# A change to a kernel

A Trainium2 kernel in raw Bass. Each change is traced through the code before it is run; then its result is given, and at the end why.

## The inputs

From the reference program:

~~~python
D_MODEL = 1024
BATCH = 1
SEQ = 256
DEPTH = 1
MLA_HEADS = 8
MLA_NOPE = 64
MLA_ROPE = 32
MLA_QK = MLA_NOPE + MLA_ROPE
MLA_V = 64
MLA_W = MLA_HEADS * MLA_V
MLA_Q_RANK = 256
MLA_KV_RANK = 128
ROPE_THETA = 10000.0
Q_BLOCK = 128
RWKV_HEADS = 8
RWKV_N = 64
RWKV_W = RWKV_HEADS * RWKV_N
DECAY_LORA = 64
AAA_LORA = 64
GATE_LORA = 128
MIX_W = MLA_W + RWKV_W
MLA_IN = MLA_Q_RANK + MLA_KV_RANK + MLA_ROPE
RWKV_IN = 3 * RWKV_W + DECAY_LORA + AAA_LORA + GATE_LORA
IN_W = MLA_IN + RWKV_IN
N_GROUPS = 4
EXPERTS_PER_GROUP = 8
N_EXPERTS = N_GROUPS * EXPERTS_PER_GROUP
TOP_K = 2
D_EXPERT = 256
NORM_EPS = 1e-6
LNX_EPS = 64e-5
DEPTH_2 = 2
D_PLE = 256
D_POOL = 512
D_CONV = D_MODEL - D_POOL
POOL_WINDOWS = (2, 4, 8, 16)
N_POOL_GROUPS = len(POOL_WINDOWS)
POOL_GROUP_DIM = D_POOL // N_POOL_GROUPS
CONV_WIDTH = 31
D_IN_PROJ = D_POOL + 2 * D_CONV
D_FF_DENSE = 2816
N_EXPERTS_2 = 8
D_FF_EXPERT = 3584
N_DENSE = (DEPTH_2 + 1) // 2
N_MOE = DEPTH_2 // 2
LN_EPS = 1e-5
def setup_inputs(seed=0):
    out = dict(first_inputs(seed))
    for name, value in second_inputs(seed + 1).items():
        if name != "x":
            out[name + "_2"] = value
    return out
def setup_inputs(seed=0):
    import zlib
    import numpy as np
    out = dict(_drawn_inputs(seed))
    spreads = {}
    factors = {'g_cq': 39.512,
     'rw_k_k': 44.671,
     'rw_k_a': 3.895,
     'rw_lnx_g': 7.944,
     'rw_lnx_b': 34.814,
     'b_group': 39.959,
     'b_expert': 22.173,
     'pool_scale_2': 5.848,
     'conv_b_2': 6.229,
     'conv_ln_g_2': 21.887,
     'conv_ln_b_2': 24.998,
     'g_kn': 16.512,
     'g_ckv': 3.293,
     'g_qn': 3.153,
     'g_mla_out': 6.902,
     'g_ffn': 4.526}
    for name, (base, spread) in spreads.items():
        noise = np.random.default_rng([zlib.crc32(name.encode()), seed]).standard_normal(out[name].shape)
        drawn = base * np.exp(spread * noise) if base else spread * noise
        out[name] = __import__('jax').numpy.asarray(drawn.astype(out[name].dtype))
    for name, factor in factors.items():
        out[name] = (out[name] * factor).astype(out[name].dtype)
    return out
~~~

## The kernel

This version passes the check below. Parts that the changes do not touch are left out, as marked.

~~~python
from contextlib import ExitStack
import numpy as np
import concourse.bass as bass
from concourse import mybir
F32 = mybir.dt.float32
I32 = mybir.dt.int32
U32 = mybir.dt.uint32
ALU = mybir.AluOpType
ACT = mybir.ActivationFunctionType
AX_X = mybir.AxisListType.X
RMAX = bass.bass_isa.ReduceOp.max
P = 128
D = 1024
S = 256
TT = S // P
KD = D // P
# ... lines 17 to 33 left out
IN_W = C_W + NF * P
# ... lines 35 to 60 left out
RUN_F = 1792
RUN_PIECE = RUN_F
RUN_BLOCK = RUN_F // 4
RUN_C = RUN_F // P
RUN_PLACES = 18
RING_RUNS = 16
# ... lines 67 to 70 left out
        self.sem = sem
        self.value = {name: n + 1 for n, name in enumerate(names)}
        self.raised = 0
    def raise_by(self, instruction, name):
        self.raised += 1
        assert self.value[name] == self.raised, (name, self.raised)
        instruction.then_inc(self.sem, 1)
# ... lines 78 to 82 left out
        for at, i in enumerate((1, 2, 3, 7, 6, 4, 5)):
# ... lines 84 to 113 left out
STEPS = {
# ... lines 115 to 161 left out
    "block2_pe": [
        "xT mix 0 0", "xT mix 0 2", "xT mix 0 1", "xT mix 0 3", "taps 0", "conv in 0 0", "conv in 0 1", "conv in 0 2",
        "conv 3 0", "pool 0", "conv sum 0", "conv squares 0", "mix 0", "xT ffn 0 0", "xT ffn 0 1", "xT ffn 0 2",
        "xT ffn 0 3", "pT 0", "xT ple 0 0", "xT ple 0 1",
# ... lines 166 to 172 stand in the diff
        "gate 0 3", "pool in 0", "conv 3 0", "squares 0", "conv std 0", "silu 0", "conv out 0", "ln1 std 0 0",
        "xT ffn 0 0", "xT ffn 0 1", "ln1 std 0 1", "xT ffn 0 2", "xT ffn 0 3", "pT 0", "ln2 std 0 0", "xT ple 0 0", "xT ple 0 1", "ln2 std 0 1", "xT ple 0 2", "xT ple 0 3", "ple gate 0 0 0",
        "ple gate 0 0 1", "ple gate 0 1 0", "ple gate 0 1 1", "xT mix 1 0", "xT mix 1 1", "xT mix 1 2", "xT mix 1 3", "gate 1 0", "gate 1 1", "gate 1 2",
# ... lines 176 to 190 stand in the diff
    "dense_dve": dense_dve_steps(),
}
def build(nc, x, positions, g_mix, w_in, g_cq, w_uq, g_ckv, w_uk, w_uv, g_qn, g_kn, g_mla_out, rw_mu, rw_w0, rw_w2,
# ... lines 194 to 197 left out
    with ExitStack() as ctx:
        def sb(name, shape, dtype=F32):
            return ctx.enter_context(nc.sbuf_tensor(name, shape, dtype))
        def sem(name):
            return ctx.enter_context(nc.semaphore(name))
        def steps(name):
            return Steps(sem(name), STEPS[name])
        ring = sb("ring", [P, PLACES * PLACE])
        x_sb = sb("x_sb", [P, TT, D])
        xn = sb("xn", [P, TT, D])
        xT = sb("xT", [P, KD, S])
# ... lines 209 to 212 left out
        before = sb("before", [P, P])
# ... lines 214 to 225 left out
        ps = ctx.enter_context(nc.psum_tensor("ps", [P, 8, 512], F32))
# ... lines 227 to 250 left out
        w_in_sb = cut(ring, 0, KD, IN_W)
# ... lines 252 to 309 left out
        ss_mla, sd_mla, rd_mla = tiny(2), tiny(2), tiny(2)
# ... lines 311 to 317 stand in the diff
        consts = steps("consts")
# ... lines 319 to 328 left out
        x_ga, x_sc, x_scT = cut(work, 0, TT, 2, P), cut(work, 512, TT, 2, P), cut(work, 1024, 2, TT, P)
        x_mid = [cut(work, 1536 + 1792 * i, 1792) for i in range(3)]
        x_y = [cut(work, 6912 + D * i, D) for i in range(2)]
# ... lines 332 to 344 left out
        diffs, w2 = rt(2, 5), rt(2, 2)
        gp = rt(2)
        comb8, mask8 = rt(2, 8), rt(2, 8)
        comb, mask, slot = rt(2, E1), rt(2, E1), rt(2, E1)
        over, over8 = rt(1), rt(8)
# ... lines 350 to 375 left out
        lnp = cut(work, 10040, 4, D)
# ... lines 377 to 383 left out
        gate_s = cut(work, 0, TT, D)
# ... lines 385 to 398 left out
        stats = cut(small, 300, TT, 2, 6)
        mv = cut(small, 324, TT, 2)
        rstd = cut(small, 328, TT)
        ld_rtr, ld_conv, ld_pool, ld_lnp, ld_p = sem("ld_rtr"), sem("ld_conv"), sem("ld_pool"), sem("ld_lnp"), sem("ld_p")
        m1 = {k: steps(f"moe1_{k}") for k in ("pe", "act", "dve")}
        piece1 = [sem(f"piece1_{i}") for i in range(HALVES)]
        ahead1 = [sem(f"ahead1_{i}") for i in range(AHEAD)]
        used1 = sem("used1")
        q_sel, q_gath, q_xg, q_scT, q_silu, q_hid, q_hT, q_hTs, q_yg, q_scat, q_add, q_turn = (
            sem("q_" + n) for n in ("sel", "gathered", "xg", "scT", "silu", "hidden", "hT", "hTs", "yg", "scattered", "added",
                                    "turned"))
        landed = [sem(f"landed_{n}") for n in range(PLACES)]
        used = sem("used")
        bl = {k: steps(f"block2_{k}") for k in ("pe", "act", "dve")}
        dn = {k: steps(f"dense_{k}") for k in ("pe", "act", "dve")}
        e_sel, e_gath, e_xg, e_scT, e_turn, e_silu, e_hid, e_hT, e_hTs, e_yg, e_scat, e_add = (
            sem("e_" + n) for n in ("sel", "gathered", "xg", "scT", "turned", "silu", "hidden", "hT", "hTs", "yg", "scattered", "added"))
# ... lines 416 to 422 stand in the diff
        last_cut = [sem(f"last_cut_{n}") for n in range(2)]
        more_done1, more_done2, more_added1 = sem("more_done1"), sem("more_done2"), sem("more_added1")
# ... lines 425 to 431 stand in the diff
            return (4, 6, 2, 4, 5, 2, 7)[i]
# ... lines 433 to 444 left out
        DOWN = [4] * 5 + [2]
# ... lines 446 to 479 left out
        MIX = [("conv", 0), ("conv", 1), ("in", 0), ("pw", 0), ("out", 0), ("out", 1)]
# ... lines 481 to 487 left out
        MOE0 = MIX1 + len(MIX)
        def read(n):
            return used, n + 1
        def read_moe(what, u):
            return MOE0 + N_EATEN - E2 * len(MOE) + MOE.index((what, u)) + 1
        RUNS = ((0,), (1, 2), (3,), (4, 5), (6, 7))
        TEAMS = ((0, 1), (2, 3), (4,))
        RANKS = (0, 3, 4, 1, 5, 6, 2, 7)
        CAPS = (CAP2, SMALL, SMALL, CAP2, SMALL, SMALL, 96, 32)
# ... lines 497 to 502 stand in the diff
            for m in RUNS[r]:
                out.append((m, at, CAPS[m]))
# ... lines 505 to 530 left out
        EATEN = pieces_in_order()
        EATEN_AT = {v: i for i, v in enumerate(EATEN)}
# ... lines 533 to 545 left out
        EARLY_PAIR = tuple((m, "w1", 0, 6) for m in RUNS[1])
        SENT = [PAIRS_FIRST[i] for i in FIRST_SENT] + [EARLY_PAIR]
# ... lines 548 to 558 stand in the diff
        for i, pair in enumerate(SENT):
            old = (None, None)
            if pair == EARLY_PAIR:
# ... lines 562 to 564 left out
            else:
                old = next(p for p in to_reuse if reuses(PLACE_OF[p[0]], pair))
                to_reuse.remove(old)
                at = PLACE_OF[old[0]]
            for h, v in enumerate(pair):
                PLACE_OF[v] = at + h
# ... lines 571 to 577 stand in the diff
        PLE_PIECES = [v for v in EATEN if PLACE_OF[v] < RING_RUNS and last_in[PLACE_OF[v]] == v][:2 + KD]
        def run_place(i, n=1):
            if i < RING_RUNS:
                return cut(ring, RUN_PIECE * i, n * RUN_PIECE)
            if i >= SPARE_RUN:
                return (x_y_flat[:, 0:RUN_PIECE], x_flat[:, 0:RUN_PIECE], x_mid[1], x_mid[2])[i - SPARE_RUN]
            return cut(lnp.rearrange("p n d -> p (n d)"), RUN_PIECE * (i - RING_RUNS), n * RUN_PIECE)
        def ple_chunk(i):
            return run_place(PLACE_OF[PLE_PIECES[i]])[:, 0:D]
# ... lines 587 to 597 left out
        def piece_landed(v):
            return run_landed[LANDED[v][0]], LANDED[v][1]
        def eaten(r, what, u):
            return used, MOE0 + EATEN_AT[RUNS[r][-1], what, u, KD - 1] + 1
# ... lines 602 to 605 left out
        def fourth(r, u, b):
            return 4 * RUN_AT[r, u] + b + 1
# ... lines 608 to 641 left out
        def _(sp):
            for t in range(TT):
# ... lines 644 to 650 stand in the diff
            wo_rows = w_o[0].rearrange("(k p) n -> p k n", p=P)
            sp.wait_ge(*pe_f("feat 5"))
# ... lines 653 to 722 left out
            def piece(n, src, slot_free=True):
# ... lines 724 to 729 left out
                dst = place(n)
                dst = dst[:, 0:int(np.prod(src.shape[1:]))]
                if len(src.shape) == 3:
                    dst = dst.rearrange("p (a b) -> p a b", a=src.shape[1])
# ... lines 734 to 758 left out
            def ple_pieces(l, n0):
                w_g = ple_gate_w_2[l].rearrange("(k p) n -> p k n", p=P)
# ... lines 761 to 775 left out
            def expert_piece(n, at, what, u):
                dst = place(n)
                if what == "w2":
                    src = exp_w2_2[0][at, u * 512:(u + 1) * 512, :].rearrange("a (j p c) n -> p (a j) (c n)", j=2, p=P)
                    dst = dst.rearrange("p (j n) -> p j n", j=2)
                else:
                    src = (exp_w1_2 if what == "w1" else exp_w3_2)[0][at]
                    src = src.rearrange("a (k p) f -> p (a k) f", p=P)[:, :, u * 512:(u + 1) * 512]
                    dst = chunked(dst, 512)
                sp.dma_start(dst, src).then_inc(landed[(n + 1) % PLACES], 16)
            def ranked(at):
                return bass.ds(sp.value_load(at, min_val=0, max_val=E2 - 1), 1)
            def run_rows_piece(v, at):
# ... lines 789 to 791 left out
                sp.dma_start(run_place(PLACE_OF[v]), src[:, k, u * RUN_F:(u + 1) * RUN_F]).then_inc(piece_landed(v)[0], 16)
            def run_down_pair(pair, at):
                m, what, u, a = pair[0]
                src = exp_w2_2[0][at, u * RUN_F:(u + 1) * RUN_F, :].rearrange("a (p c) n -> p (a c n)", p=P)
                for v in pair:
                    sp.wait_ge(*run_free(v))
                sp.dma_start(run_place(PLACE_OF[pair[0]], 2), src[:, RUN_PIECE * a:RUN_PIECE * (a + 2)]).then_inc(
                    piece_landed(pair[0])[0], 16)
# ... lines 800 to 814 stand in the diff
                        last_pieces(which)
                elif pair[0][1] == "w2":
                    run_down_pair(pair, which[pair[0][0]])
# ... lines 818 to 822 left out
            sp.wait_ge(*bl["dve"]("over"))
            for team in TEAMS:
                members = [m for r in team for m in RUNS[r]]
                which = {0: slice(0, 1)} if 0 in members else {}
# ... lines 827 to 834 left out
            with sp.If(extra2 > 0):
                sp.wait_ge(used, MOE0 + N_EATEN)
                with sp.Fori(E2, E2 + EXTRA) as e:
                    at = ranked(order_i[0:1, bass.ds(e - E2, 1)])
                    for i, (what, u) in enumerate(MOE):
                        n = MOE0 + i
                        sp.wait_ge(used, e * len(MOE) + (n - PLACES + 1 + N_EATEN - E2 * len(MOE)))
                        expert_piece(n, at, what, u)
                sp.wait_ge(more_done2, 1)
            w_g = ple_gate_w_2[1].rearrange("(k p) n -> p k n", p=P)
            w_p = ple_w_2[1].rearrange("(k p) n -> p k n", p=P)
            for i, v in enumerate(PLE_PIECES):
                sp.wait_ge(used, MOE0 + EATEN_AT[v] + 1)
# ... lines 848 to 860 stand in the diff
            def link(ins):
                count[0] += 1
                ins.then_inc(pool_step, 1)
                pool.wait_ge(pool_step, count[0])
# ... lines 865 to 966 left out
        def _(act):
            count = [0]
            def link(ins):
                count[0] += 1
                ins.then_inc(act_step, 1)
                act.wait_ge(act_step, count[0])
# ... lines 973 to 1059 left out
            def sigmoids(to, bank, rows_of, name):
                act.wait_ge(*pe_f(f"low rank {name}"))
                for j in range(J):
                    b = ROWS[rows_of] + j
                    ins = act.activation(to[:, j, :], ps[:, bank + j // 2, (j % 2) * S:(j % 2 + 1) * S], ACT.Sigmoid,
                                         bias=cols[:, b:b + 1])
# ... lines 1066 to 1180 left out
            def mixer_act(l):
# ... lines 1182 to 1211 left out
                for t in range(TT):
                    act.wait_ge(*bd(f"ln1 var {l} {t}"))
# ... lines 1214 to 1216 left out
            def last_tail_act():
                for t in range(TT):
                    act.wait_ge(*bd(f"ln2 var 1 {t}"))
                    ba.raise_by(act.activation(rstd[:, t:t + 1], rstd[:, t:t + 1], ACT.Sqrt), f"ln2 std 1 {t}")
                    for g in range(2):
# ... lines 1222 to 1232 stand in the diff
                    ba.raise_by(act.activation(rstd[:, t:t + 1], rstd[:, t:t + 1], ACT.Sqrt), f"ln2 std 0 {t}")
                    for g in range(2):
                        turned_half("ple 0", 2 * t + g, 6 + g)
                for t in range(TT):
                    for n in range(2):
                        act.wait_ge(*(read(PLE0 + 2) if (t, n) == (1, 1) else bp(f"ple gate 0 {t} {n}")))
# ... lines 1239 to 1260 left out
            act.wait_ge(*bd("diffs"))
            ba.raise_by(act.activation(diffs, diffs, ACT.Exp), "exp")
            def team_act(g):
                team, last = TEAMS[g], g == len(TEAMS) - 1
                for u in range(NU):
# ... lines 1266 to 1271 stand in the diff
                        for b in range(4):
# ... lines 1273 to 1288 stand in the diff
                it = e + E2
                for u in range(UNITS):
                    b = u % 2
                    act.wait_ge(used, it * len(MOE) + read_moe("w1", u))
# ... lines 1293 to 1295 left out
                    if u == 2:
                        act.wait_ge(e_turn, e + 1)
                        act.activation(sc_T, ps[:, 6, 0:2 * P].rearrange("p (t n) -> p t n", t=TT), ACT.Copy).then_inc(e_scT, 1)
                act.wait_ge(used, it * len(MOE) + read_moe("w2", UNITS - 1))
                act.activation(yg.rearrange("p (b n) -> p b n", b=2), ps[:, 4:6, :], ACT.Copy).then_inc(e_yg, 1)
# ... lines 1301 to 1308 left out
        def _(pe):
# ... lines 1310 to 1322 left out
            def early_features(k):
                for i in range(EARLY):
                    for u in range(2):
                        f0 = C_W + (2 * i + u) * P
                        ins = mm(ps[:, 4 + 2 * i + u, 0:S], w_in_sb[:, k, f0:f0 + P], xT[:, k, :], start=(k == 0), stop=(k == KD - 1))
# ... lines 1328 to 1334 stand in the diff
                    if k == KD - 1:
# ... lines 1336 to 1782 left out
            def mixer_pe(l, n0):
# ... lines 1784 to 1869 left out
                ins.then_inc(used, 1)
# ... lines 1871 to 1873 left out
                for t in range(TT):
# ... lines 1875 to 1878 left out
                    else:
                        ins.then_inc(used, 2)
            def last_ple_pe():
# ... lines 1882 to 1901 stand in the diff
                pe.wait_ge(*ba("pT 0"))
                pe.wait_ge(*dd("u4 w2"))
                for t in range(TT):
                    for n in range(2):
                        for k in range(2):
                            ins = mm(ps[:, 2 * t + n, :], pT_last[:, k, t * P:(t + 1) * P], wp[:, k, n * 512:(n + 1) * 512],
                                     start=(k == 0), stop=(k == 1))
                            if (t, n, k) == (0, 0, 0):
                                ins.then_inc(used, 1)
                ins.then_inc(used, 1)
# ... lines 1912 to 1914 left out
                def gate(t, n):
                    for k in range(KD):
                        ins = mm(ps[:, 4 + 2 * t + n, :], xT[:, k, t * P:(t + 1) * P], wg[k // 4][:, k % 4, n * 512:(n + 1) * 512],
                                 start=(k == 0), stop=(k == KD - 1))
                    if (t, n) == (1, 1):
                        ins.then_inc(used, 2)
                    else:
                        bp.raise_by(ins, f"ple gate 0 {t} {n}")
# ... lines 1923 to 1988 left out
            def down_part(j):
# ... lines 1990 to 1994 left out
                last = j == len(DOWN) - 1
                def part(i, left, right):
# ... lines 1997 to 2065 left out
            def rows_piece(r, what, u, k):
# ... lines 2067 to 2071 left out
                for b in range(4):
                    if k == 0:
                        bank_free(r, what, u, b)
                    for m, at, width in tiles_of(r):
                        kw = {} if width == P else {"tile_position": (0, at)}
# ... lines 2077 to 2093 left out
            def run_turned(r, u):
# ... lines 2095 to 2097 left out
                for b in range(4):
# ... lines 2099 to 2104 left out
                    if b == 3 and u == NU - 1:
                        pe.wait_ge(run_sel, selected(r))
                        if r != team[0]:
                            pe.wait_ge(run_scT, r)
# ... lines 2109 to 2111 left out
            def down_piece(r, u, a):
                g = team_of(r)
                bank, turned = 4 + 2 * side_of(r), mid_buffers(r, u)[1]
                if g > 0 and (u, a) == (0, 0):
                    pe.wait_ge(run_add, 2 * (g - 1) + side_of(r) + 1)
                w = {}
# ... lines 2118 to 2138 stand in the diff
                pe.wait_ge(run_scT, team[-1] + 1)
                pe.wait_ge(run_y, team[-1] + 1)
                for t in range(TT):
# ... lines 2142 to 2145 left out
                    ins.then_inc(run_scat, 1)
            def spread_ln_row(n):
                if n == 0:
                    pe.wait_ge(ld_ln_rows, 16 * 2)
                    pe.wait_ge(*ba("pT 1"))
                else:
                    pe.wait_ge(ln_copied, 2)
                one = slice(64 * n, 64 * n + 1)
                for h in range(2):
                    ins = mm(ps[:, 6 + h, :], ones[one, :], x_y[1][one, h * 512:(h + 1) * 512], start=True, stop=True)
                ins.then_inc(ln_spread, 1)
            def team_pe(g):
                team, last = TEAMS[g], g == len(TEAMS) - 1
                for u in range(NU):
                    for r in team:
                        if u == 0:
                            pe.wait_ge(*((run_xg, r + 1) if r else (first_xg, 1)))
                        for k in range(KD):
# ... lines 2164 to 2169 stand in the diff
                            team_scatter(g - 1)
                    for r in team:
                        for k in range(KD):
                            rows_piece(r, "w3", u, k)
                    for r in team:
                        if r != team[0] and u == NU - 1 and not last:
                            pe.wait_ge(run_xg, TEAMS[g + 1][-1] + 1)
                        run_turned(r, u)
                        for a in range(KD):
                            if r == team[0] and u == NU - 1 and not last and a == 4:
                                pe.wait_ge(run_hTs, fourth(r, u, 3))
                                pe.wait_ge(run_scT, r + 1)
# ... lines 2182 to 2189 stand in the diff
                        for k in range(2):
# ... lines 2191 to 2208 stand in the diff
                        for k in range(2):
                            ins = mm(ps[:, PLE_AT[t][n], :], pT_last[:, k, t * P:(t + 1) * P], ple_chunk(k)[:, n * 512:(n + 1) * 512],
# ... lines 2211 to 2275 left out
            pe.wait_ge(*bd("over"))
            extra2 = pe.value_load(over_i[0:1, 0:1], min_val=0, max_val=S // CAP2 - 1)
            for g in range(1, len(TEAMS)):
# ... lines 2279 to 2285 stand in the diff
                with pe.Fori(0, EXTRA) as e:
                    expert_pe(e)
# ... lines 2288 to 2296 left out
        def _(dve):
# ... lines 2298 to 2300 left out
            def link(ins):
                count[0] += 1
                ins.then_inc(dve_step, 1)
                dve.wait_ge(dve_step, count[0])
            def mark(stage, ins, name):
                stage.raise_by(ins, name)
                dve.wait_ge(*stage(name))
# ... lines 2308 to 2501 left out
            first, second = slice(0, N), slice(N, P)
# ... lines 2503 to 2711 left out
            for g, w in enumerate(WINDOWS):
                link(ts(rc[:, g, :], iota[:, 0:16], 1.0, float(w), ALU.add, ALU.min))
# ... lines 2714 to 2722 stand in the diff
                if t == 0:
                    if (l, which) == (1, "ln2"):
                        dve.wait_ge(ln_copied, 4)
                    else:
                        dve.wait_ge(ld_lnp, 16 * (6 if l == 1 else 4))
                link(stt(x_t, x_t, mv[:, t, 0:1], lnp[:, gain, :], ALU.subtract, ALU.mult))
                dve.wait_ge(*ba(f"{which} std {l} {t}"))
                link(rec(rstd[:, t:t + 1], rstd[:, t:t + 1]))
                mark(bd, stt(x_t, x_t, rstd[:, t:t + 1], lnp[:, gain + 1, :], ALU.mult, ALU.add), f"{which} {l} {t}")
# ... lines 2732 to 2969 left out
            def team_add(g, t, banks):
                n_add = 2 * g + t
                dve.wait_ge(run_scat, n_add + 1)
                if n_add:
                    dve.wait_ge(run_add, n_add)
                x_t, kept = (v[:, t, :].rearrange("p (b n) -> p b n", b=2) for v in (x_sb, xn))
                to_add = ps[:, banks[0]:banks[1] + 1, :]
                if g == 0:
                    stt(x_t, kept, ALPHA, to_add, ALU.mult, ALU.add).then_inc(run_add, 1)
                else:
                    dve.tensor_tensor(x_t, x_t, to_add, ALU.add).then_inc(run_add, 1)
            ADDED = 2 * len(TEAMS)
# ... lines 2982 to 3033 left out
            dve.wait_ge(*ba("x kept 1"))
# ... lines 3035 to 3045 stand in the diff
                dve.wait_ge(e_sel_w, n)
# ... lines 3047 to 3054 left out
            def expert_dve(e):
                it, n9 = e + E2, e + 1
                k_next = bass.ds(dve.snap(e + 1), 1)
                for u in range(UNITS):
                    b = u % 2
                    dve.wait_ge(used, it * len(MOE) + read_moe("w3", u))
# ... lines 3061 to 3074 left out
            with dve.If(extra2 > 0):
                dve.wait_ge(run_add, ADDED)
                dve.tensor_tensor(slot_of[:, :, 0:E2], slot_of[:, :, 0:E2], spread(cap_of, 1, TT), ALU.subtract).then_inc(e_shift, 1)
                dve.wait_ge(e_shift, 1)
                dve.tensor_scalar(slot_of[:, :, E2:EXTRA], slot_of[:, :, TWICE:TWICE + 1], -float(CAP2), None, ALU.add).then_inc(e_shift, 1)
                dve.wait_ge(e_shift, 2)
                dve.memset(sc_T, 0.0).then_inc(e_scT, 1)
                dve.memset(yg, 0.0).then_inc(e_yg, 1)
                select(slice(0, 1), 1)
                take_x(1)
                with dve.Fori(0, EXTRA) as e:
                    expert_dve(e)
# ... lines 3087 to 3104 stand in the diff
          "pool_scale_2", "conv_w_2", "conv_b_2", "conv_ln_g_2", "conv_ln_b_2", "conv_pw_2", "w_out_2", "ln1_g_2", "ln1_b_2",
          "dense_w1_2", "dense_w3_2", "dense_w2_2", "router_w_2", "exp_w1_2", "exp_w3_2", "exp_w2_2", "ln2_g_2", "ln2_b_2",
# ... lines 3107 to 3120 left out
~~~

## The check

Each version is built for the chip and then run in the instruction-level simulator with its race detector on. The run must end, and the outputs must be finite and agree with the reference within bounds. A version can fail by a data race, a semaphore race, a deadlock, NaN or inf, wrong values, a read of memory that it has not written, or a refusal by the build. The simulator fills memory that was never written with NaN and refuses most reads of bytes that still belong to an earlier tile.

## Change 1, to the kernel above

~~~diff
--- before.py
+++ after.py
@@ -166,7 +166,7 @@
         "ple gate 0 0 0", "xT ple 0 2", "xT ple 0 3", "ple gate 0 0 1", "ple gate 0 1 0", "xT mix 1 0", "xT mix 1 1", "xT mix 1 2", "xT mix 1 3", "taps 1",
         "conv in 1 0", "conv in 1 1", "conv in 1 2", "conv 3 1", "pool 1", "conv sum 1", "conv squares 1", "mix 1",
         "xT ffn 1 0", "xT ffn 1 1", "xT ffn 1 2", "xT ffn 1 3", "logits", "places", "pT 1", "ple 1", "xT ple 1 0",
-        "xT ple 1 1", "ple gate 1 0 0", "xT ple 1 2", "xT ple 1 3", "ple gate 1 0 1", "ple gate 1 1 0", "ple gate 1 1 1",
+        "xT ple 1 1", "ple gate 1 0", "xT ple 1 2", "xT ple 1 3", *(f"ple gate 1 {i}" for i in range(1, 5)),
     ],
     "block2_act": [
         "xT mix 0 0", "xT mix 0 2", "xT mix 0 1", "xT mix 0 3", "gate 0 0", "gate 0 1", "gate 0 2",
@@ -176,15 +176,14 @@
         "gate 1 3", "pool in 1", "conv 3 1", "squares 1", "conv std 1", "silu 1", "conv out 1",
         "ln1 std 1 0", "xT ffn 1 0", "xT ffn 1 1", "ln1 std 1 1", "xT ffn 1 2", "xT ffn 1 3", "x kept 0", "x kept 1",
         "exp", "pT 1", "ln2 std 1 0", "xT ple 1 0", "xT ple 1 1", "ln2 std 1 1", "xT ple 1 2", "xT ple 1 3",
-        "ple gate 1 0 0", "ple gate 1 0 1", "ple gate 1 1 0", "ple gate 1 1 1",
+        *(f"ple gate 1 {i}" for i in range(5)),
     ],
     "block2_dve": [
         "pads 0", "taps 0", "conv in 0 0", "conv in 0 1", "conv in 0 2", "conv in 0 3", "conv 0", "pooled 0",
         "pool out 0", "centred 0", "conv var 0", "conv normed 0", "ln1 var 0 0", "ln1 0 0", "ln1 var 0 1", "ln1 0 1", "ln2 var 0 0", "ln2 0 0", "ln2 var 0 1",
         "ln2 0 1", "x 0 0 0", "x 0 0 1", "x 0 1 0", "x 0 1 1", "pads 1", "taps 1", "conv in 1 0", "conv in 1 1", "conv in 1 2", "conv in 1 3",
         "conv 1", "pooled 1", "pool out 1", "centred 1", "conv var 1", "conv normed 1", "ln1 var 1 0", "ln1 1 0", "ln1 var 1 1",
-        "ln1 1 1", "mask", "over", "diffs", "ln2 var 1 0", "ln2 1 0", "ln2 var 1 1", "ln2 1 1", "x 1 0 0",
-        "x 1 0 1", "x 1 1 0", "x 1 1 1",
+        "ln1 1 1", "mask", "over", "diffs", "ln2 var 1 0", "ln2 1 0", "ln2 var 1 1", "ln2 1 1", *(f"x 1 {i}" for i in range(5)),
     ],
     "dense_pe": dense_pe_steps(),
     "dense_act": dense_act_steps(),
@@ -311,7 +310,7 @@
         bonus, d_end = tiny(2, H), tiny(J, NCH)
         mean, var = tiny(16), tiny(16)
         ld_x, ld_rows, ld_front, ld_gain = sem("ld_x"), sem("ld_rows"), sem("ld_front"), sem("ld_gain")
-        ld_win = [sem(f"ld_win_{k}") for k in range(KD)]
+        ld_chunk = [sem(f"ld_chunk_of_w_in_then_last_gate_{k}") for k in range(KD)]
         ld_uq, ld_woa, ld_wob = sem("ld_uq"), sem("ld_woa"), sem("ld_wob")
         out_written, gate_ready = sem("out_written"), sem("gate_ready")
         pool_step, act_step, dve_step = sem("pool_step"), sem("act_step"), sem("dve_step")
@@ -416,7 +415,7 @@
         run_rows, run_silu, run_hid, run_hTd, run_hTs, run_sel_w, run_sel, run_gath, run_xg, run_scT, run_y, run_scat, run_add = (
             sem("run_" + n) for n in ("rows", "silu", "hidden", "hT", "hTs", "sel_w", "sel", "gathered", "xg", "scT", "y",
                                       "scattered", "added"))
-        last_y = sem("last_y")
+        last_y, left_scat, left_add = sem("last_y"), sem("left_scattered"), sem("left_added")
         ld_ln_rows, ln_spread, ln_copied = sem("ld_ln_rows"), sem("ln_spread"), sem("ln_copied")
         first_gath, first_xg = sem("first_gathered"), sem("first_xg")
         run_landed = [sem(f"run_landed_{n}") for n in range(EARLY_RUN + 2)]
@@ -425,7 +424,7 @@
         q_y_left, q_yg_left, q_scat_left, q_add_left = (
             sem("q_" + n + "_left") for n in ("y", "yg", "scattered", "added"))
         q_sel_w, q_shift, e_sel_w, e_shift = sem("q_sel_w"), sem("q_shift"), sem("e_sel_w"), sem("e_shift")
-        ld_gate_w, ld_ple_w = sem("ld_gate_w"), sem("ld_ple_w")
+        ld_ple_w = sem("ld_ple_w")
         ld_shift = [sem(f"ld_shift_{jj}") for jj in range(2)]
         EARLY = 2
         def feat_bank(i):
@@ -497,6 +496,7 @@
         TWICE = RANKS.index(2)
         EXTRA = E2 + 1
         NU = F2 // RUN_F
+        LAST_PARTS = ((0, 0, 0, 512), (0, 1, 0, 512), (1, 0, 0, 512), (1, 1, 0, 256), (1, 1, 256, 512))
         SCATTER_AT, GATE_AT, PLE_AT = ((6, 7), (4, 5)), ((6, 7), (4, 5)), ((0, 1), (2, 3))
         def slots_of_run(r):
             at, out = 0, []
@@ -548,11 +548,27 @@
         N_FIRST = len(SENT)
         SENT += [p for p in PAIRS if p not in SENT]
         LAST = [(m, "w2", NU - 1, a) for a in range(KD - 4, KD) for m in RUNS[-1]]
-        LAST_CUT = 3 * RUN_F // 7
+        LAST_CUT = 5 * RUN_F // 7
+        def last_segments(a):
+            n, second = (a - KD + 4) // 2, (a - KD) % 2
+            base = 512 * n
+            if second:
+                return [(0, 10, base + 256, 256), (256, 11, base, 512), (768, 12, base, 512), (1280, 13, base, 512)]
+            return [(0, 7, base, 512), (512, 8, base, 512), (1024, 9, base, 512), (1536, 10, base, 256)]
+        def segments(r, u, a):
+            if (RUNS[r][0], "w2", u, a) in LAST:
+                return last_segments(a)
+            at0, out = RUN_PIECE * a, []
+            while at0 < RUN_PIECE * (a + 1):
+                c, n0 = at0 // D, at0 % D
+                n = min(512 - n0 % 512, RUN_PIECE * (a + 1) - at0)
+                out.append((at0 - RUN_PIECE * a, c, n0, n))
+                at0 += n
+            return out
         def reuses(at, pair):
             if at == SPARE_RUN:
                 return pair[0][1] != "w2" and pair[0][0] in [m for r in TEAMS[0] for m in RUNS[r]]
-            return at != RING_RUNS or pair[0][0] not in RUNS[-1] or pair[0][1:3] != ("w2", NU - 1)
+            return at != RING_RUNS or pair[0][0] not in RUNS[-1] or pair[0][2] != NU - 1
         PLACE_OF, BEFORE, LANDED = {}, {}, {}
         raised = [0] * (EARLY_RUN + 2)
         to_reuse = [p for p in PAIRS if p != EARLY_PAIR]
@@ -571,7 +587,7 @@
                 BEFORE[v] = old[h]
                 whole = v[1] == "w2" and v not in LAST
                 if h == 0 or not whole:
-                    raised[at + h] += 16
+                    raised[at + h] += 32 if v in LAST else 16
                 LANDED[v] = (at if whole else at + h, raised[at if whole else at + h])
         N_EATEN = len(EATEN)
         last_in = {PLACE_OF[v]: v for v in EATEN}
@@ -644,7 +660,7 @@
                 sp.dma_start(x_sb[:, t, :], x[0, t * P:(t + 1) * P, :]).then_inc(ld_x, 16)
             sp.dma_start(gcol[:, 0, :], g_mix[0].rearrange("(p k) -> p k", k=KD)).then_inc(ld_gain, 16)
             for k in range(KD):
-                sp.dma_start(w_in_sb[:, k, :], w_in[0].rearrange("(p k) n -> p k n", k=KD)[:, k, :]).then_inc(ld_win[k], 16)
+                sp.dma_start(w_in_sb[:, k, :], w_in[0].rearrange("(p k) n -> p k n", k=KD)[:, k, :]).then_inc(ld_chunk[k], 16)
             sp.dma_start(w_uq_sb, w_uq[0].rearrange("(k p) h d -> p k (h d)", p=P)).then_inc(ld_uq, 16)
             sp.dma_start(w_uk_sb, w_uk[0].rearrange("p h d -> p (h d)")).then_inc(ld_uq, 16)
             sp.dma_start(w_uv_sb, w_uv[0].rearrange("p h d -> p (h d)")).then_inc(ld_uq, 16)
@@ -800,15 +816,24 @@
             def last_pieces(which):
                 for v in LAST:
                     m, what, u, a = v
-                    src = exp_w2_2[0][which[m], u * RUN_F:(u + 1) * RUN_F, :].rearrange("a (p c) n -> p (a c n)", p=P)
-                    cut_at = LAST_CUT if a == KD - 1 else RUN_PIECE
+                    src = exp_w2_2[0][which[m], u * RUN_F:(u + 1) * RUN_F, :].rearrange("a (p c) n -> p (a c) n", p=P)
+                    dst = run_place(PLACE_OF[v])
+                    n, second = (a - KD + 4) // 2, (a - KD) % 2
+                    base = 512 * n
                     sp.wait_ge(*run_free(v))
-                    sp.dma_start(run_place(PLACE_OF[v])[:, 0:cut_at], src[:, RUN_PIECE * a:RUN_PIECE * a + cut_at]).then_inc(
-                        piece_landed(v)[0], 16)
+                    if second:
+                        end = LAST_CUT if a == KD - 1 else RUN_PIECE
+                        sp.dma_start(dst[:, 0:256], src[:, 10, base + 256:base + 512]).then_inc(piece_landed(v)[0], 16)
+                        sp.dma_start(dst[:, 256:end].rearrange("p (c n) -> p c n", n=512),
+                                     src[:, 11:11 + (end - 256) // 512, base:base + 512]).then_inc(piece_landed(v)[0], 16)
+                    else:
+                        sp.dma_start(dst[:, 0:1536].rearrange("p (c n) -> p c n", n=512), src[:, 7:10, base:base + 512]).then_inc(
+                            piece_landed(v)[0], 16)
+                        sp.dma_start(dst[:, 1536:], src[:, 10, base:base + 256]).then_inc(piece_landed(v)[0], 16)
                 for m, what, u, a in LAST[-2:]:
-                    src = exp_w2_2[0][which[m], u * RUN_F:(u + 1) * RUN_F, :].rearrange("a (p c) n -> p (a c n)", p=P)
-                    sp.dma_start(run_place(PLACE_OF[m, what, u, a])[:, LAST_CUT:],
-                                 src[:, RUN_PIECE * a + LAST_CUT:RUN_PIECE * (a + 1)]).then_inc(last_cut[RUNS[-1].index(m)], 16)
+                    src = exp_w2_2[0][which[m], u * RUN_F:(u + 1) * RUN_F, :].rearrange("a (p c) n -> p (a c) n", p=P)
+                    sp.dma_start(run_place(PLACE_OF[m, what, u, a])[:, LAST_CUT:], src[:, 13, 512:]).then_inc(
+                        last_cut[RUNS[-1].index(m)], 16)
             def run_pair(pair, which):
                 if pair[0] in LAST:
                     if pair[0] == LAST[0]:
@@ -848,13 +873,12 @@
                 if i < 2:
                     sp.dma_start(ple_chunk(i), w_p[:, i, :]).then_inc(ld_ple_w, 16)
                 else:
-                    sp.dma_start(ple_chunk(i), w_g[:, i - 2, :]).then_inc(ld_gate_w, 16)
-            for t in range(TT):
-                for n in range(2):
-                    half = slice(n * 512, (n + 1) * 512)
-                    sp.wait_ge(*bl["dve"](f"x 1 {t} {n}"))
-                    sp.dma_start(out[0, t * P:(t + 1) * P, half], x_sb[:, t, half]).then_inc(out_written, 16)
-            sp.wait_ge(out_written, 16 * 2 * TT)
+                    sp.dma_start(ple_chunk(i), w_g[:, i - 2, :]).then_inc(ld_chunk[i - 2], 16)
+            for part, (t, n, n0, n1) in enumerate(LAST_PARTS):
+                half = slice(n * 512 + n0, n * 512 + n1)
+                sp.wait_ge(*bl["dve"](f"x 1 {part}"))
+                sp.dma_start(out[0, t * P:(t + 1) * P, half], x_sb[:, t, half]).then_inc(out_written, 16)
+            sp.wait_ge(out_written, 16 * len(LAST_PARTS))
         @block.gpsimd
         def _(pool):
             count = [0]
@@ -1222,11 +1246,10 @@
                         act.wait_ge(*bp(f"xT ple 1 {2 * t + g}"))
                         ba.raise_by(act.activation(xT[:, 4 * g:4 * g + 4, t * P:(t + 1) * P],
                                                    ps[:, 4 + g, :].rearrange("p (k t) -> p k t", k=4), ACT.Copy), f"xT ple 1 {2 * t + g}")
-                for t in range(TT):
-                    for n in range(2):
-                        act.wait_ge(*bp(f"ple gate 1 {t} {n}"))
-                        ba.raise_by(act.activation(gate_s[:, t, n * 512:(n + 1) * 512], ps[:, GATE_AT[t][n], :], ACT.Sigmoid),
-                                    f"ple gate 1 {t} {n}")
+                for part, (t, n, n0, n1) in enumerate(LAST_PARTS):
+                    act.wait_ge(*bp(f"ple gate 1 {part}"))
+                    ba.raise_by(act.activation(gate_s[:, t, n * 512 + n0:n * 512 + n1], ps[:, GATE_AT[t][n], n0:n1], ACT.Sigmoid),
+                                f"ple gate 1 {part}")
             def tail_act():
                 for t in range(TT):
                     act.wait_ge(*bd(f"ln2 var 0 {t}"))
@@ -1266,6 +1289,10 @@
                     if last and u == NU - 1:
                         act.wait_ge(*bp("pT 1"))
                         ba.raise_by(act.activation(pT_last, ps[:, 7, :].rearrange("p (k t) -> p k t", k=2), ACT.Copy), "pT 1")
+                    for n in range(2) if last and u == NU - 1 else ():
+                        act.wait_ge(ln_spread, n + 1)
+                        for h in range(2):
+                            act.activation(lnp[:, 2 + n, h * 512:(h + 1) * 512], ps[:, 6 + h, :], ACT.Copy).then_inc(ln_copied, 1)
                     for r in team:
                         if r == team[0] and RUN_AT[r, u] > 0:
                             act.wait_ge(run_hid, 4 * RUN_AT[r, u])
@@ -1273,16 +1300,15 @@
                             act.wait_ge(*block_done(r, "w1", u, b))
                             act.activation(mid_buffers(r, u)[0][:, b * RUN_BLOCK:(b + 1) * RUN_BLOCK], ps[:, b, 0:RUN_BLOCK],
                                            ACT.Silu).then_inc(run_silu, 1)
-                    for n in range(2) if last and u == NU - 1 else ():
-                        act.wait_ge(ln_spread, n + 1)
-                        for h in range(2):
-                            act.activation(lnp[:, 2 + n, h * 512:(h + 1) * 512], ps[:, 6 + h, :], ACT.Copy).then_inc(ln_copied, 1)
                     for r in team if u == NU - 1 else ():
-                        act.wait_ge(*eaten(r, "w2", u))
                         s = side_of(r)
                         if last:
-                            act.activation(x_y[s][:, 0:512], ps[:, 4 + 2 * s, :], ACT.Copy).then_inc(run_y, 1)
+                            act.wait_ge(used, MOE0 + EATEN_AT[RUNS[r][-1], "w2", u, KD - 3] + 1)
+                            act.activation(x_y[s][:, 0:512], ps[:, 4, :], ACT.Copy).then_inc(run_y, 1)
+                            act.wait_ge(*eaten(r, "w2", u))
+                            act.activation(x_y[s][:, 512:], ps[:, 5, :], ACT.Copy).then_inc(last_y, 1)
                         else:
+                            act.wait_ge(*eaten(r, "w2", u))
                             act.activation(x_y[s].rearrange("p (b n) -> p b n", b=2), ps[:, 4 + 2 * s:6 + 2 * s, :],
                                            ACT.Copy).then_inc(run_y, 1)
             def expert_act(e):
@@ -1328,7 +1354,7 @@
                     if k == KD - 1:
                         pe_f.raise_by(ins, f"feat {i}")
             for k in range(KD):
-                pe.wait_ge(ld_win[k], 16)
+                pe.wait_ge(ld_chunk[k], 16)
                 pe.wait_ge(*dve_f(f"xT {k}"))
                 for t in range(TT):
                     ins = mm(ps[:, t, 0:C_W], xT[:, k, t * P:(t + 1) * P], w_in_sb[:, k, 0:C_W], start=(k == 0), stop=(k == KD - 1))
@@ -1882,20 +1908,22 @@
                 pe.wait_ge(ld_ple_w, 16 * 2)
                 pe.wait_ge(*ba("pT 1"))
                 bp.raise_by(ple_products(), "ple 1")
-                def gate(t, n):
+                def gate(part):
+                    t, n, n0, n1 = LAST_PARTS[part]
                     for k in range(KD):
-                        ins = mm(ps[:, GATE_AT[t][n], :], xT[:, k, t * P:(t + 1) * P], ple_chunk(2 + k)[:, n * 512:(n + 1) * 512],
+                        if part == 0:
+                            pe.wait_ge(ld_chunk[k], 32)
+                        ins = mm(ps[:, GATE_AT[t][n], n0:n1], xT[:, k, t * P:(t + 1) * P], ple_chunk(2 + k)[:, n * 512 + n0:n * 512 + n1],
                                  start=(k == 0), stop=(k == KD - 1))
-                    bp.raise_by(ins, f"ple gate 1 {t} {n}")
+                    bp.raise_by(ins, f"ple gate 1 {part}")
                 turn_tile(x_sb, bp, "xT ple 1", 0, [bd("ln2 1 0")], 4)
-                pe.wait_ge(ld_gate_w, 16 * KD)
                 pe.wait_ge(*ba("xT ple 1 1"))
-                gate(0, 0)
+                gate(0)
                 turn_tile(x_sb, bp, "xT ple 1", 1, [bd("ln2 1 1")], 4)
-                gate(0, 1)
+                gate(1)
                 pe.wait_ge(*ba("xT ple 1 3"))
-                gate(1, 0)
-                gate(1, 1)
+                for part in range(2, len(LAST_PARTS)):
+                    gate(part)
             def ple_pe(n0):
                 has(n0)
                 wp = place(n0)[:, 0:2 * D].rearrange("p (k n) -> p k n", k=2)
@@ -2118,21 +2146,16 @@
                 for m in RUNS[r]:
                     pe.wait_ge(*piece_landed((m, "w2", u, a)))
                     w[m] = run_place(PLACE_OF[m, "w2", u, a])
-                at0, end = RUN_PIECE * a, RUN_PIECE * (a + 1)
-                while at0 < end:
-                    c, n0 = at0 // D, at0 % D
-                    n = min(512 - n0 % 512, end - at0)
-                    if n0 == 0 and c % 4 == 0:
-                        pe.wait_ge(run_hTs, fourth(r, u, c // 4))
-                    if (RUNS[r][0], "w2", u, a) == LAST[-2] and at0 == RUN_PIECE * a + LAST_CUT:
+                for at0, c, n0, n in segments(r, u, a):
+                    if at0 == 0 or n0 == 0 and c % 4 == 0:
+                        pe.wait_ge(run_hTs, fourth(r, u, 3 if (RUNS[r][0], "w2", u, a) in LAST else c // 4))
+                    if (RUNS[r][0], "w2", u, a) == LAST[-2] and at0 == LAST_CUT:
                         for landed_rest in last_cut:
                             pe.wait_ge(landed_rest, 16)
                     for m, at, width in tiles_of(r):
                         kw = {} if width == P else {"tile_position": (0, at)}
                         ins = mm(ps[at:at + width, bank + n0 // 512, n0 % 512:n0 % 512 + n], turned[:, c * P + at:c * P + at + width],
-                                 w[m][:, at0 - RUN_PIECE * a:at0 - RUN_PIECE * a + n],
-                                 start=(u == 0 and c == 0), stop=(u == NU - 1 and c == RUN_C - 1), **kw)
-                    at0 += n
+                                 w[m][:, at0:at0 + n], start=(u == 0 and c == 0), stop=(u == NU - 1 and c == RUN_C - 1), **kw)
                 ins.then_inc(used, len(RUNS[r]))
             def team_scatter(g):
                 team = TEAMS[g]
@@ -2164,6 +2187,8 @@
                             if (r, u, k) == (0, 0, 4):
                                 pe.wait_ge(run_xg, 1)
                             rows_piece(r, "w1", u, k)
+                            if last and u == NU - 1 and k in (2, 5):
+                                spread_ln_row(k // 3)
                             if (r, u, k) == (0, 0, 5):
                                 run_gather(1, 6)
                         if u == 0 and r == team[0] and g > 0:
@@ -2182,8 +2207,8 @@
                                 for s, r_next in enumerate(TEAMS[g + 1]):
                                     run_gather(r_next, 2 * s)
                             down_piece(r, u, a)
-                            if last and u == NU - 1 and a in (0, 3):
-                                spread_ln_row(a // 3)
+                            if last and u == NU - 1 and a == KD - 2:
+                                last_scatter(0)
                     if last and u == 0:
                         pe.wait_ge(ld_p, 16 * TT * 2)
                         pe.wait_ge(run_add, 2 * g)
@@ -2191,18 +2216,17 @@
                             for t in range(TT):
                                 ins = turn_(ps[:, 7, k * S + t * P:k * S + (t + 1) * P], p_sb[t][:, k * P:(k + 1) * P], ident[:, :])
                         bp.raise_by(ins, "pT 1")
-            def last_scatter():
+            def last_scatter(n):
                 r = TEAMS[-1][0]
-                pe.wait_ge(run_scT, r + 1)
-                pe.wait_ge(ln_copied, 4)
-                pe.wait_ge(run_y, r + 1)
-                for n in range(2):
-                    if n == 1:
-                        pe.wait_ge(last_y, 1)
-                    for t in range(TT):
-                        ins = mm(ps[:, SCATTER_AT[t][n], :], x_scT[:, 0, t, :], x_y[0][:, n * 512:(n + 1) * 512], start=True, stop=True)
-                        if n == 1:
-                            ins.then_inc(run_scat, 1)
+                if n == 0:
+                    pe.wait_ge(run_scT, r + 1)
+                    pe.wait_ge(ln_copied, 4)
+                    pe.wait_ge(run_y, r + 1)
+                else:
+                    pe.wait_ge(last_y, 1)
+                for t in range(TT):
+                    mm(ps[:, SCATTER_AT[t][n], :], x_scT[:, 0, t, :], x_y[0][:, n * 512:(n + 1) * 512], start=True,
+                       stop=True).then_inc(run_scat if n else left_scat, 1)
             def ple_products():
                 for t in range(TT):
                     for n in range(2):
@@ -2279,7 +2303,7 @@
                 if g == len(TEAMS) - 1:
                     no_overflow = pe.mark_branch_hint_location()
                 team_pe(g)
-            last_scatter()
+            last_scatter(1)
             pe.br_cond(extra2 < 1, "experts_done", "more_experts").branch_hint(no_overflow)
             with nc.body("more_experts", valid_engines=[pe.engine]):
                 gather(1)
@@ -2714,9 +2738,9 @@
             link(rec(rc, rc))
             link(red(quarter, ident[:, :].rearrange("p (b c) -> p c b", c=TILE), AX_X, ALU.add))
             mark(m1d, dve.memset(up[:, :, 0:16], 0.0), "done")
-            def layer_norm(l, which, gain, bias, t):
+            def layer_norm(l, which, gain, bias, t, stats_known=False):
                 x_t = x_sb[:, t, :]
-                for b in range(2):
+                for b in range(2) if not stats_known else ():
                     link(dve.bn_stats(stats[:, t, b, :], x_sb[:, t, b * 512:(b + 1) * 512]))
                 link(dve.bn_aggr(mv[:, t, :], stats[:, t].rearrange("p b n -> p (b n)")))
                 mark(bd, ts(rstd[:, t:t + 1], mv[:, t, 1:2], LN_EPS, None, ALU.add), f"{which} var {l} {t}")
@@ -3035,11 +3059,22 @@
             run_take(1, 6)
             for g in range(len(TEAMS)):
                 team_dve(g)
-            r = TEAMS[-1][0]
-            dve.wait_ge(*eaten(r, "w2", NU - 1))
-            dve.tensor_copy(x_y[0][:, 512:], ps[:, 5, :]).then_inc(last_y, 1)
+            def half_stats(t, b):
+                link(dve.bn_stats(stats[:, t, b, :], x_sb[:, t, b * 512:(b + 1) * 512]))
+            link(dve.memset(stats, 0.0))
+            dve.wait_ge(run_add, ADDED - TT)
             for t in range(TT):
-                team_add(len(TEAMS) - 1, t, sorted(SCATTER_AT[t]))
+                dve.wait_ge(left_scat, t + 1)
+                dve.tensor_tensor(x_sb[:, t, 0:512], x_sb[:, t, 0:512], ps[:, SCATTER_AT[t][0], :], ALU.add).then_inc(left_add, 1)
+            for t in range(TT):
+                dve.wait_ge(left_add, t + 1)
+                half_stats(t, 0)
+            for t in range(TT):
+                dve.wait_ge(run_scat, ADDED - TT + t + 1)
+                dve.tensor_tensor(x_sb[:, t, 512:], x_sb[:, t, 512:], ps[:, SCATTER_AT[t][1], :], ALU.add).then_inc(run_add, 1)
+                if t == 0:
+                    dve.wait_ge(run_add, ADDED - 1)
+                    half_stats(0, 1)
             def select(k, n):
                 dve.tensor_tensor(ga_sel, spread(iota[:, :], 1, TT), slot_of[:, :, k].to_broadcast([P, TT, P]),
                                   ALU.is_equal).then_inc(e_sel_w, 1)
@@ -3087,18 +3122,22 @@
                 for t in range(TT):
                     add_y(EXTRA + 1, t)
                 dve.wait_ge(e_add, 2 * (EXTRA + 1))
+                for t in range(TT):
+                    for b in range(2):
+                        dve.bn_stats(stats[:, t, b, :], x_sb[:, t, b * 512:(b + 1) * 512]).then_inc(e_shift, 1)
+                dve.wait_ge(e_shift, 2 + 2 * TT)
             dve.wait_ge(run_add, ADDED)
-            link(dve.memset(stats, 0.0))
             for t in range(TT):
-                layer_norm(1, "ln2", 2, 3, t)
+                if t > 0:
+                    half_stats(t, 1)
+                layer_norm(1, "ln2", 2, 3, t, True)
             dve.wait_ge(*bp("ple 1"))
-            for t in range(TT):
-                for n in range(2):
-                    half = slice(n * 512, (n + 1) * 512)
-                    dve.wait_ge(*ba(f"ple gate 1 {t} {n}"))
-                    g_t = gate_s[:, t, half]
-                    link(tt(g_t, g_t, ps[:, PLE_AT[t][n], :], ALU.mult))
-                    mark(bd, tt(x_sb[:, t, half], x_sb[:, t, half], g_t, ALU.add), f"x 1 {t} {n}")
+            for part, (t, n, n0, n1) in enumerate(LAST_PARTS):
+                half = slice(n * 512 + n0, n * 512 + n1)
+                dve.wait_ge(*ba(f"ple gate 1 {part}"))
+                g_t = gate_s[:, t, half]
+                link(tt(g_t, g_t, ps[:, PLE_AT[t][n], n0:n1], ALU.mult))
+                mark(bd, tt(x_sb[:, t, half], x_sb[:, t, half], g_t, ALU.add), f"x 1 {part}")
 INPUTS = ["x", "positions", "g_mix", "w_in", "g_cq", "w_uq", "g_ckv", "w_uk", "w_uv", "g_qn", "g_kn", "g_mla_out", "rw_mu",
           "rw_w0", "rw_w2", "rw_a0", "rw_a2", "rw_g2", "rw_k_k", "rw_k_a", "rw_r_k", "rw_lnx_g", "rw_lnx_b", "w_o", "g_ffn",
           "w_group", "b_group", "w_expert", "b_expert", "w_gate", "w_up", "w_down", "p_2", "w_in_2", "pool_w_2",
~~~

### Trace

**1. Hunks in order.**
- The step lists get five "ple gate 1 i" on PE and ACT, and five "x 1 i" on DVE.
- `ld_win` becomes `ld_chunk`, which also takes over from `ld_gate_w`.
- `last_y` is joined by `left_scat` and `left_add`.
- `LAST_PARTS` cuts the final (t=1, n=1) half into columns 0:256 and 256:512.
- `LAST_CUT` is 1280, `last_segments` and `segments` are new, and `reuses` is tighter.
- `raised` adds 32 for `LAST` pieces.
- SP changes the `w_in`, last-piece, gate-weight and output DMAs.
- ACT takes sigmoids by part, earlier `lnp` copies, and both `x_y[0]` halves.
- PE gets gates by part, `down_piece` over segments, an earlier `spread_ln_row`, and a two-part `last_scatter`.
- DVE adds by halves and computes statistics early.

**2. Step counts.** PE does two turns, `gate(0)`, two turns, `gate(1)`, then parts 2, 3 and 4. The list reads "ple gate 1 0", "xT ple 1 2", "xT ple 1 3", then 1 to 4, so it matches. ACT and DVE each raise five. The output total is 16*5 = 80 from five DMAs.

**3. Last weight pieces.** `RUN_F` is 1792, so c runs 0..13, and a=4 starts at flat 7168, which is c=7.
- a=4: c 7, 8, 9 columns 0:512 and c 10 columns 0:256, in all 1792.
- a=5: c 10 columns 256:512, then c 11..13, in all 1792.
- a=6 and a=7 repeat this with base 512.

For a=7, `end` is 1280 and (1280-256)//512 = 2 chunks, c 11 and 12. The remainder, `src[:, 13, 512:]`, is 512 wide and goes to 1280:1792. Source and destination shapes agree, and PE's segments use the same offsets.

**4. Landing counts.** Each `LAST` piece has exactly two DMAs of 16 on its landing semaphore, against `32 if v in LAST else 16`. PE waits for the full value. The remainder is covered at `at0 == LAST_CUT`, now relative: a=7 has at0 = 0, 256, 768, 1280, so the wait on both `last_cut` semaphores is reached.

**5. Is the hidden operand ready for the reordered c?** The line `3 if (RUNS[r][0], "w2", u, a) in LAST` waits for all four blocks at at0 == 0. For ordinary pieces a chunk group starts at n0 == 0, c%4 == 0, as before. Start flags are only at c == 0, u == 0, and all of those come in early pieces. Bank 4 ends at a=5 and bank 5 at a=7.

**6. ACT reading bank 4 early.** ACT waits for `EATEN_AT[..., KD - 3] + 1`, the end of a=5, given that `EATEN` follows PE's order (that function is left out). PE then writes only bank 5. `last_scatter(0)` after a=6 waits for `run_y` 5 before writing banks 6 and 4. `last_scatter(1)` waits for `last_y` before banks 7 and 5. No bank is shared between engines here.

**7. Spreading the LN rows earlier.** Banks 6 and 7 are used at w1, u=1, k=2 and k=5. Before that PE passed `run_add` >= 4 and waits for ACT's "pT 1". ACT copies after `ln_spread` 1, letting `spread_ln_row(1)` pass `ln_copied` 2, then copies again; its silu follows. There is no cycle. Could weights still sit in `lnp`? Places 16 and 17 cover 0:3584, overlapping rows 2 and 3. `reuses` now refuses them to the last run for every `what` at u = 1, and the u=0 readers precede the spread in PE order. The DMA of `ld_ln_rows` is left out.

**8. DVE adds and statistics.** `ADDED` is 6. DVE waits for `run_add` 4, then `left_scat` 1 and 2, and reads banks 6 and 4. Second halves wait for `run_scat` 5 and 6 and read banks 7 and 5. `half_stats(0, 0)` and `(1, 0)` wait for `left_add`; `(0, 1)` waits for `run_add` 5; `(1, 1)` comes after 6. The overflow branch recomputes all four: `e_shift` goes 2 to 6, which is `2 + 2 * TT`. The aliases of `small` are mostly left out.

**9. `ld_chunk`.** The first use reaches 16. The gate row adds 16 after its piece has been eaten, long after the 16 was waited for. PE waits for 32 per k in part 0, and later parts follow that in order.

**10. Gate parts against PSUM banks.** `GATE_AT` is ((6, 7), (4, 5)). Part 0 uses bank 6, part 1 bank 7, part 2 bank 4. Parts 3 and 4 both use `GATE_AT[1][1]` = bank 5, columns 0:256 and 256:512. PE runs `for part in range(2, len(LAST_PARTS)): gate(part)`. In `gate`, the only wait is `if part == 0`, so the eight matmuls of part 4 follow part 3's at once. ACT does `act.wait_ge(*bp("ple gate 1 3"))` and then reads `ps[:, 5, 0:256]`.

Does any line order this read against part 4's writes? PE waits for no ACT step after "xT ple 1 3". ACT's wait names only part 3. DVE acts later still. Nothing closes it.

**11. Is that a conflict though the columns differ?** The Trainium skill's PSUM page says a TensorE write and a ScalarE access to one bank and quadrant at the same time collide, disjoint columns included, with an error and wrong reads. All 128 partitions are in both accesses. Eight 256-column matmuls take most of a microsecond, and ACT's read begins when part 3 ends or when its part 2 sigmoid is done, so the two overlap. Before the change each gate half had its own bank and was complete when read. Part 4's `start=True` clears bits only, so part 3's data would be intact byte for byte.

**12. Weighing.** Counts, segments, early copies and statistics hold on the printed lines. The one unordered pair is ACT's part 3 read with PE's part 4 write in bank 5, near the end. The bytes are disjoint, so a detector looking only at bytes would let it through; one that applies the bank rule reports it. The forecast is a PSUM bank conflict, with that doubt left.

Verdict before the run: it fails with a data race (chance of passing: 42 in 100).

### Result

The version failed with a data race.

~~~text
PsumBankConflict: PSUM bank conflict (core 0): Activation READ(ps) and the earlier PE WRITE(ps) both use PSUM bank 5, partitions 0-31, and nothing orders them: the earlier instruction is PE instruction #5142 and engine Activation is only synchronized with PE instructions through #5134.
Prior Instruction I-9462 :  PE Matmult out=[dt.float32@ps_set+2816:[[4096, 128], [1, 256]]] in=[dt.float32@ring_set+25856:[[28672, 128], [1, 256]], dt.float32@xT_set+1920:[[2048, 128], [1, 128]]] start_tensor_calc=False stop_tensor_calc=True tile_size=(128, 128) tile_position=(0, 0)  update:S[block2_pe]++1
Current Instruction I-3089 : ACT Activation wait:S[block2_pe]>=54 out=[dt.float32@work_set+1536:[[14368, 128], [1, 256]]] in=[dt.float32@ps_set+2560:[[4096, 128], [1, 256]], 0, 1, 0] func=ActivationFunctionType.Sigmoid  update:S[block2_act]++1
~~~

## Trying a fix

Step 10 found it: ACT's part 3 sigmoid reads bank 5 at `ps_set+2560` behind `block2_pe` 54, while PE #5142 writes `ps_set+2816`. Part 4 needs another bank: 6 is released by ACT's part 0 sigmoid, so the split stays and part 3's read holds nothing up.

~~~diff
--- before.py
+++ after.py
@@ -498,4 +498,5 @@
         NU = F2 // RUN_F
         LAST_PARTS = ((0, 0, 0, 512), (0, 1, 0, 512), (1, 0, 0, 512), (1, 1, 0, 256), (1, 1, 256, 512))
+        PART_BANKS = (6, 7, 4, 5, 6)
         SCATTER_AT, GATE_AT, PLE_AT = ((6, 7), (4, 5)), ((6, 7), (4, 5)), ((0, 1), (2, 3))
         def slots_of_run(r):
@@ -1249,5 +1250,5 @@
                 for part, (t, n, n0, n1) in enumerate(LAST_PARTS):
                     act.wait_ge(*bp(f"ple gate 1 {part}"))
-                    ba.raise_by(act.activation(gate_s[:, t, n * 512 + n0:n * 512 + n1], ps[:, GATE_AT[t][n], n0:n1], ACT.Sigmoid),
+                    ba.raise_by(act.activation(gate_s[:, t, n * 512 + n0:n * 512 + n1], ps[:, PART_BANKS[part], n0:n1], ACT.Sigmoid),
                                 f"ple gate 1 {part}")
             def tail_act():
@@ -1911,8 +1912,10 @@
                 def gate(part):
                     t, n, n0, n1 = LAST_PARTS[part]
+                    if part == 4:
+                        pe.wait_ge(*ba("ple gate 1 0"))
                     for k in range(KD):
                         if part == 0:
                             pe.wait_ge(ld_chunk[k], 32)
-                        ins = mm(ps[:, GATE_AT[t][n], n0:n1], xT[:, k, t * P:(t + 1) * P], ple_chunk(2 + k)[:, n * 512 + n0:n * 512 + n1],
+                        ins = mm(ps[:, PART_BANKS[part], n0:n1], xT[:, k, t * P:(t + 1) * P], ple_chunk(2 + k)[:, n * 512 + n0:n * 512 + n1],
                                  start=(k == 0), stop=(k == KD - 1))
                     bp.raise_by(ins, f"ple gate 1 {part}")
~~~

Part 4 now writes bank 6 only after ACT has read part 0 there, and ACT reads part 4 only after its last matmul. Part 3 keeps bank 5 alone. ACT's part 0 needs only PE's part 0 and earlier steps, so the new wait makes no cycle; no step count changes. The DVE tail and the output writes of parts 3 and 4 come later than the reported read, so a second fault could still show there, but their printed waits hold. Chance of passing: 89 in 100.

The patched version passed the check.

The run confirms the new bank and its wait together; the patched version was not run on a chip. It cures the fault and keeps the five parts, giving up only part 4's freedom to precede ACT's part 0 sigmoid. "Part 4 needs another bank" is false: a wait for ACT's "ple gate 1 3" would also order it. "ACT's part 0 needs only PE's part 0 and earlier steps" is false: ACT's "xT ple 1 3" precedes it, and PE's turn for that follows `gate(0)`. That turn still precedes part 4 in PE's order, so there is no cycle.

## Why change 1 failed

The deciding rule, stated by the message and by the Trainium skill's PSUM page, is that two engines on the same bank and quadrant must be ordered, whatever the columns. Before the change each gate half had a bank of its own, and ACT waited for that half's last matmul. By the same page a chip would be harmed if the accesses overlap: a collision error and wrong read data. Here they likely do (not run).

The trace in hindsight. Steps 10 and 11 decided it and hold. The result settles step 12's doubt: the checker applies the bank rule, not a byte rule. Step 6 rested on the left-out order of `EATEN`, step 7 left open the DMA behind `ld_ln_rows`, and step 8 the aliases of `small`; the patched version keeps those lines unchanged and its run reports nothing there.

To carry over. When a change splits one PSUM result into column parts so that another engine can start on the first, check the bank of each part: the later part's matmuls need another bank, or a wait for the earlier part's read, and a reused bank needs a wait for its previous reader.
